# A change to a kernel

A Trainium2 kernel in Tile for eight cores. Each change is traced through the code before it is run; then its result is given, and at the end why.

## The inputs

From the reference program:

~~~python
D_MODEL = 2048
BATCH = 1
SEQ = 1024
DEPTH = 1
CHUNK = 64
HEAD_DIM = 64
N_HEADS = 16
N_KV_HEADS = 2
GROUP = N_HEADS // N_KV_HEADS
ATTN_WIDTH = N_HEADS * HEAD_DIM
KV_WIDTH = N_KV_HEADS * HEAD_DIM
WINDOW = 128
WINDOW_CHUNKS = WINDOW // CHUNK
BAND = WINDOW_CHUNKS * CHUNK
N_BUCKETS = 32
MAX_DISTANCE = 128
CONV_WIDTH = D_MODEL // 2
CONV_K = 3
D_MIX = ATTN_WIDTH + CONV_WIDTH
SPLIT_SIZES = (ATTN_WIDTH, KV_WIDTH, KV_WIDTH, ATTN_WIDTH,
               CONV_WIDTH, CONV_WIDTH, CONV_WIDTH, CONV_WIDTH)
SPLIT_POINTS = tuple(int(s) for s in np.cumsum(SPLIT_SIZES)[:-1])
IN_COLS = int(sum(SPLIT_SIZES))
EPS = 1e-6
NEG = -1e30
kernel_name = "hymba_swa_sink_shortconv_t5bias"
_drawn_inputs = setup_float32
def setup_float32(seed: int = 0) -> dict:
    key = jax.random.key(0)
    ks = jax.random.split(key, 9)
    f32 = jnp.float32
    x = jax.random.normal(ks[0], (BATCH, SEQ, D_MODEL), f32)
    norm_w = 1.0 + 0.02 * jax.random.normal(ks[1], (DEPTH, D_MODEL), f32)
    w_in = jax.random.normal(ks[2], (DEPTH, D_MODEL, IN_COLS), f32) * D_MODEL ** -0.5
    sinks = jax.random.normal(ks[3], (DEPTH, N_HEADS), f32)
    conv_w = jax.random.normal(ks[4], (DEPTH, CONV_K, CONV_WIDTH), f32) * CONV_K ** -0.5
    conv_b = 0.01 * jax.random.normal(ks[5], (DEPTH, CONV_WIDTH), f32)
    w_out = jax.random.normal(ks[6], (DEPTH, D_MIX, D_MODEL), f32) * D_MIX ** -0.5
    rel_bias = 0.5 * jax.random.normal(ks[7], (N_BUCKETS, N_HEADS), f32)
    final_norm_w = 1.0 + 0.02 * jax.random.normal(ks[8], (D_MODEL,), f32)
    return {"x": x, "norm_w": norm_w, "w_in": w_in, "sinks": sinks,
            "conv_w": conv_w, "conv_b": conv_b, "w_out": w_out,
            "rel_bias": rel_bias, "final_norm_w": final_norm_w}
def setup_float32(seed=0):
    import zlib
    import numpy as np
    out = dict(_drawn_inputs(seed))
    spreads = {}
    factors = {'norm_w': 3.449, 'sinks': 64.0, 'conv_b': 61.587, 'final_norm_w': 8.186, 'rel_bias': 5.706}
    for name, (base, spread) in spreads.items():
        noise = np.random.default_rng([zlib.crc32(name.encode()), seed]).standard_normal(out[name].shape)
        drawn = base * np.exp(spread * noise) if base else spread * noise
        out[name] = __import__('jax').numpy.asarray(drawn.astype(out[name].dtype))
    for name, factor in factors.items():
        out[name] = (out[name] * factor).astype(out[name].dtype)
    return out
def setup_inputs():
    return {k: jnp.asarray(v).astype(jnp.bfloat16) for k, v in setup_float32(0).items()}
~~~

## The kernel

This version passes the check below.

~~~python
import math
import numpy as np
import concourse.bass as bass
import concourse.tile as tile
from concourse import mybir
from concourse.masks import make_identity
from concourse.libnrt import PhysicalAddress, get_dma_mask_from_physical, logical_to_physical_core_id
from concourse.kernels.custom_comms.operand import DstId, remote_transfer
BF = mybir.dt.bfloat16
F32 = mybir.dt.float32
ALU = mybir.AluOpType
ACTF = mybir.ActivationFunctionType
AX = mybir.AxisListType
D = 2048
KT = 16
HALO = 64
TOK = 512
EPS = 1e-6
NEG8 = -8e30
def input_shard_spec():
    q = ("core_b", "hbm")
    return {
        "w_out": (None, None, q),
        "sinks": (None, q),
        "conv_w": (None, None, q),
        "conv_b": (None, q),
        "rel_bias": (None, q),
        "final_norm_w": (q,),
    }
def _onehot():
    rel = np.arange(192) - 127
    n = -rel
    half, me = 16, 8
    ret = (n < 0).astype(np.int32) * half
    n = np.abs(n)
    nf = np.maximum(n, 1).astype(np.float32)
    large = me + (np.log(nf / me) / math.log(128 / me) * (half - me)).astype(np.int32)
    large = np.minimum(large, half - 1)
    b = ret + np.where(n < me, n, large).astype(np.int32)
    e = np.zeros((32, 192), np.float32)
    e[b, np.arange(192)] = 8.0
    return e
HALF_GROUP = 4
ENGINES = 16
def _routes(parity):
    phys = [logical_to_physical_core_id(lg, parity, trn_type="TRN2") for lg in range(128)]
    table = {}
    for lg, ps in enumerate(phys):
        chip = lg - lg % 8
        rank = lg % 8
        first = chip + rank - rank % 4
        taken, group = 0, []
        for r in range(first, first + 4):
            pd = phys[r]
            free = get_dma_mask_from_physical(ps, pd) & ~taken
            eng = [e for e in range(ENGINES) if free >> e & 1][:4]
            assert len(eng) == 4
            m = sum(1 << e for e in eng)
            taken |= m
            group.append((pd, m))
        root = phys[chip]
        table[ps] = (rank, group, (root, get_dma_mask_from_physical(ps, root)))
    return table
def kernel(tc, ins, outs):
    nc = tc.nc
    x, w_in = ins["x"], ins["w_in"]
    out = outs[0]
    ET = mybir.EngineType
    routes = [_routes(0), _routes(1)]
    with (
        tc.sbuf_pool(name="sb", bufs=1) as sb,
        tc.sbuf_pool(name="wk", bufs=2) as wk,
        tc.psum_pool(name="ps", bufs=1) as ps,
        tc.tile_pool(name="dr", bufs=1, space=bass.MemoryType.DRAM) as dr,
        tc.manual_schedule(engines={ET.PE, ET.SP, ET.DVE, ET.Activation, ET.Pool}),
    ):
        warm = sb.tile([128, 512], BF, name="warm")
        nc.vector.memset(warm[:], 0.0)
        wps = ps.tile([128, 512], F32, tag="b7", name="wps")
        for _ in range(9):
            nc.tensor.matmul(wps[:], warm[:, 0:128], warm[:], start=True, stop=True)
        params = sb.tile([24, 128], BF, name="params")
        nc.scalar.dma_start(out=params[0:16, :], in_=ins["norm_w"][0].rearrange("(a b) -> a b", a=16))
        nc.scalar.dma_start(out=params[16:22, :], in_=ins["conv_w"][0].rearrange("t (a b) -> (t a) b", a=2))
        nc.scalar.dma_start(out=params[22:24, :], in_=ins["conv_b"][0].rearrange("(a b) -> a b", a=2))
        ident = sb.tile([128, 128], BF, name="ident")
        make_identity(nc, ident[:])
        pid_sp = nc.sync.partition_id()
        half_sp, cq_sp = pid_sp // 4, pid_sp % 4
        pid_g = nc.gpsimd.partition_id()
        cq_g = pid_g % 4
        pid_v = nc.vector.partition_id()
        half_v, cq_v = pid_v // 4, pid_v % 4
        xT = sb.tile([128, KT, HALO + TOK], BF, name="xT")
        Wkv = sb.tile([128, KT, 256], BF, tag="wA", name="Wkv")
        Wq = sb.tile([128, KT, 256], BF, tag="wB", name="Wq")
        Wg = sb.tile([128, KT, 2, 256], BF, tag="wC", name="Wg")
        Wc = sb.tile([128, KT, 3, 256], BF, name="Wc")
        wv = w_in[0].rearrange("(k p) c -> p k c", p=128)
        w5 = w_in[0][:, 1280:6400].rearrange("(k p) (s c) -> p k s c", p=128, s=5)
        csl = bass.ds(cq_sp * 256, 256)
        cslg = bass.ds(cq_g * 256, 256)
        ks = [(0, 1), (1, 2), (2, 4), (4, 8), (8, 12), (12, 16)]
        def load_x(k0, k1):
            nc.sync.dma_start_transpose(
                out=xT[:, k0:k1, HALO:], in_=x[0][bass.ds(half_sp * 512, 512), 128 * k0 : 128 * k1]
            )
        def load_kv(eng, k0, k1):
            eng.dma_start(out=Wkv[:, k0:k1, :], in_=wv[:, k0:k1, 1024:1280])
        load_kv(nc.scalar, 0, 4)
        relb = sb.tile([32, 4], BF, name="relb")
        nc.scalar.dma_start(out=relb[:], in_=ins["rel_bias"][:, :])
        eh = nc.inline_tensor(_onehot(), name="t5_onehot")
        eh_sb = sb.tile([32, 192], F32, name="eh_sb")
        nc.scalar.dma_start(out=eh_sb[:], in_=eh[:, :])
        sink = sb.tile([128, 2], BF, name="sink")
        for gi, (k0, k1) in enumerate(ks):
            if k1 - k0 == 1:
                nc.gpsimd.dma_start(out=Wg[:, k0, :, :], in_=w5[:, k0, 0:5:4, cslg])
            else:
                for s in range(2):
                    nc.gpsimd.dma_start(out=Wg[:, k0:k1, s, :], in_=w5[:, k0:k1, 4 * s, cslg])
            if gi == 1:
                identf = sb.tile([128, 128], F32, name="identf")
                make_identity(nc, identf[:])
        for h in range(2):
            src = ins["sinks"][0].rearrange("(p h) -> h p", h=2)[h : h + 1, :]
            nc.gpsimd.dma_start(out=sink[64 * h : 64 * h + 64, :], in_=src.to_broadcast([64, 2]))
        ones = sb.tile([128, 2], F32, name="ones")
        nc.vector.memset(ones[:], 1.0)
        mhalf = sb.tile([128, 8], F32, name="mhalf")
        nc.vector.memset(mhalf[:], -0.5)
        epsb = sb.tile([128, 1], F32, name="epsb")
        nc.vector.memset(epsb[:], EPS)
        flags = sb.tile([128, 4], F32, name="flags")
        nc.vector.memset(flags[:, 0:1], 0.0)
        nc.vector.memset(flags[:, 1:2], 1.0)
        nc.vector.memset(flags[:, 2:3], NEG8)
        nc.vector.memset(flags[:, 3:4], 0.0)
        keep = sb.tile([128, 1], F32, name="keep")
        nc.vector.tensor_copy(keep[:], flags[:, bass.ds(half_v, 1)])
        negm = sb.tile([128, 1], F32, name="negm")
        nc.vector.tensor_copy(negm[:], flags[:, bass.ds(half_v + 2, 1)])
        pT_ps = ps.tile([128, 24], BF, tag="b7", name="pT_ps")
        nc.tensor.transpose(pT_ps[:], params[:], ident[0:24, 0:24])
        pT = sb.tile([128, 24], F32, name="pT")
        nc.vector.tensor_copy(pT[:], pT_ps[:])
        for gi, (k0, k1) in enumerate(ks):
            load_x(k0, k1)
            nc.sync.dma_start(out=Wq[:, k0:k1, :], in_=wv[:, k0:k1, csl])
            if k0 >= 4:
                load_kv(nc.sync, k0, k1)
            if gi == 4:
                nc.sync.dma_start_transpose(out=xT[:, :, 0:HALO], in_=x[0][bass.ds(half_sp * 448, 64), :])
        relf = sb.tile([32, 4], F32, name="relf")
        t_sb = sb.tile([4, 192], BF, name="t_sb")
        xs0 = sb.tile([128, 2, HALO + TOK], BF, name="xs0")
        xs = [xs0[:, k] if k < 2 else xT[:, k] for k in range(KT)]
        acc = sb.tile([128, HALO + TOK], F32, name="acc")
        wkv = sb.tile([128, KT, 2, 64], BF, name="wkv")
        P1 = [ps.tile([128, TOK], F32, tag=f"b{i}", name=f"p1_{i}") for i in range(7)]
        def lhs1(i, k):
            if i == 0:
                return wkv[:, k, :, :].rearrange("p a b -> p (a b)")
            j = (i - 1) % 2
            if i < 3:
                return Wq[:, k, 128 * j : 128 * j + 128]
            return Wg[:, k, (i - 3) // 2, 128 * j : 128 * j + 128]
        def mm1(i, k):
            nc.tensor.matmul(P1[i][:], lhs1(i, k), xs[k][:, HALO:], start=(k == 0), stop=(k == KT - 1))
        sqs = {}
        def square(k):
            sq = wk.tile([128, TOK], F32, tag="w0", name="sq")
            nc.scalar.activation(sq[:], xT[:, k, HALO:], ACTF.Square)
            sqs[k] = sq
        def scale(k):
            nc.vector.tensor_scalar(xs[k][:, HALO:], xT[:, k, HALO:], pT[:, k : k + 1], None, op0=ALU.mult)
        def accum(k):
            if k == 0:
                nc.vector.tensor_copy(acc[:, HALO:], sqs[k][:])
            else:
                nc.vector.tensor_add(acc[:, HALO:], acc[:, HALO:], sqs[k][:])
        for k0, k1 in [(0, 4)] + ks[3:]:
            nc.vector.tensor_copy(
                wkv[:, k0:k1, :, :],
                Wkv[:, k0:k1, :].rearrange("p k (s h c) -> p k s h c", s=2, h=2)[:, :, :, bass.ds(cq_v // 2, 1), :].rearrange("p k s o c -> p k s (o c)"),
            )
            for k in range(k0, k1):
                square(k)
                scale(k)
                if k >= 1:
                    accum(k - 1)
                if k < 12:
                    for i in (1, 2, 0, 3, 4, 5, 6):
                        mm1(i, k)
                if k == 3:
                    nc.vector.tensor_copy(relf[:], relb[:])
                    t_ps = ps.tile([4, 192], F32, tag="b7", name="t_ps")
                    nc.tensor.matmul(t_ps[:], relf[:], eh_sb[:], start=True, stop=True)
                    nc.vector.tensor_copy(t_sb[:], t_ps[:])
        accum(KT - 1)
        sqh = sb.tile([128, KT, HALO], F32, name="sqh")
        nc.scalar.activation(sqh[:], xT[:, :, 0:HALO], ACTF.Square)
        nc.vector.tensor_tensor(
            xs0[:, :, 0:HALO], xT[:, 0:2, 0:HALO], pT[:, 0:2].unsqueeze(2).to_broadcast([128, 2, HALO]), op=ALU.mult
        )
        nc.vector.tensor_reduce(acc[:, 0:HALO], sqh[:].rearrange("p k t -> p t k"), axis=AX.X, op=ALU.add)
        nc.vector.tensor_tensor(
            xT[:, 2:, 0:HALO], xT[:, 2:, 0:HALO], pT[:, 2:KT].unsqueeze(2).to_broadcast([128, KT - 2, HALO]), op=ALU.mult
        )
        scr = dr.tile([4, 64, 192], BF, name="scr")
        nc.sync.dma_start(out=scr[:], in_=t_sb[:].unsqueeze(1).to_broadcast([4, 64, 192]))
        def load_c(s, k0, k1):
            nc.sync.dma_start(out=Wc[:, k0:k1, s, :], in_=w5[:, k0:k1, 1 + s, csl])
        for k0, k1 in ((0, 8), (8, 16)):
            load_c(0, k0, k1)
        bias = sb.tile([128, 2, 2, 128], BF, name="bias")
        sf = scr[:].rearrange("h i u -> h (i u)")
        for p in range(2):
            for h in range(2):
                src = sf[2 * p + h : 2 * p + h + 1, 63 : 63 + 64 * 191].rearrange("o (i u) -> (o i) u", u=191)[:, 0:128]
                nc.sync.dma_start(out=bias[64 * h : 64 * h + 64, 0, p, :], in_=src)
        for s in (1, 2):
            for k0, k1 in ((0, 8), (8, 16)):
                load_c(s, k0, k1)
        wo = sb.tile([128, KT, 512], BF, name="wo")
        nc.sync.dma_start(out=wo[:], in_=ins["w_out"][0].rearrange("(k p) c -> p k c", p=128))
        xres = sb.tile([128, 4, 512], BF, name="xres")
        nc.sync.dma_start(
            out=xres[:],
            in_=x[0][bass.ds(half_sp * 512, 512), bass.ds(cq_sp * 512, 512)].rearrange("(t p) c -> p t c", p=128),
        )
        fw = sb.tile([128, 512], BF, name="fw")
        nc.sync.dma_start(out=fw[:], in_=ins["final_norm_w"].rearrange("(a b) -> a b", a=1).to_broadcast([128, 512]))
        st = ps.tile([128, 8], F32, tag="b7", name="st")
        blk = [HALO, HALO + 128, HALO + 256, HALO + 384, 0]
        for j, b in enumerate(blk):
            nc.tensor.matmul(st[:, j : j + 1], acc[:, b : b + 128], ones[:, 0:1], start=True, stop=True, skip_group_check=True)
        r = sb.tile([128, 5], F32, name="r")
        nc.vector.tensor_scalar(r[:], st[:, 0:5], 1.0 / D, EPS, op0=ALU.mult, op1=ALU.add)
        nc.gpsimd.tensor_tensor(r[:], r[:], mhalf[:, 0:5], op=ALU.pow)
        bias0 = sb.tile([128, 2, 2, 128], BF, name="bias0")
        nc.vector.tensor_copy(bias[:, 1, :, :], bias[:, 0, :, :])
        nc.vector.tensor_copy(bias0[:], bias[:])
        nc.vector.tensor_scalar(bias0[:, 0, :, 0:64], bias[:, 0, :, 0:64], negm[:], None, op0=ALU.add)
        sinkf = sb.tile([128, 2], F32, name="sinkf")
        nc.vector.tensor_copy(sinkf[:], sink[:])
        for i in (0, 1):
            for k in range(12, KT):
                mm1(i, k)
        RB = sb.tile([128, HALO + TOK], F32, name="RB")
        RBp = ps.tile([128, TOK], F32, tag="b7", name="RBp")
        for j in range(4):
            nc.tensor.matmul(RBp[:, 128 * j : 128 * j + 128], r[:, j : j + 1].to_broadcast([128, 128]), identf[:], start=True, stop=True, skip_group_check=True)
        nc.scalar.copy(RB[:, HALO:], RBp[:])
        for k in range(12, KT):
            mm1(2, k)
        hb = ps.tile([128, 2, HALO], F32, tag="b7", name="hb")
        nc.tensor.matmul(hb[:, 0, :], r[:, 4:5].to_broadcast([128, 128]), identf[:, 0:HALO], start=True, stop=True, skip_group_check=True)
        for k in range(KT):
            nc.tensor.matmul(hb[:, 1, :], lhs1(0, k), xs[k][:, 0:HALO], start=(k == 0), stop=(k == KT - 1), skip_group_check=True)
        nc.scalar.copy(RB[:, 0:HALO], hb[:, 0, :])
        for i in (3, 4, 5, 6):
            for k in range(12, KT):
                mm1(i, k)
        kvT = sb.tile([128, HALO + TOK], BF, name="kvT")
        kT2 = sb.tile([128, HALO + TOK], BF, name="kT2")
        nc.vector.tensor_mul(kvT[:, HALO:], P1[0][:], RB[:, HALO:])
        qT = []
        for p in range(2):
            t = sb.tile([128, TOK], BF, name=f"qT{p}")
            nc.vector.tensor_mul(t[:], P1[1 + p][:], RB[:, HALO:])
            qT.append(t)
        nc.vector.tensor_mul(kvT[:, 0:HALO], hb[:, 1, :], RB[:, 0:HALO])
        nc.scalar.copy(kT2[64:128, :], kvT[0:64, :])
        sg = [sb.tile([128, TOK], BF, name=f"sg{i}") for i in range(4)]
        gss = {}
        def presilu(i):
            gs = wk.tile([128, TOK], F32, tag=f"gs{i % 2}", name="gs")
            nc.vector.tensor_mul(gs[:], P1[3 + i][:], RB[:, HALO:])
            th = sb.tile([128, TOK], F32, name=f"th{i}")
            nc.scalar.activation(th[:], gs[:], ACTF.Tanh, scale=0.5)
            gss[i] = (gs, th)
        def gate(i):
            gs, th = gss[i]
            nc.vector.scalar_tensor_tensor(sg[i][:], th[:], 1.0, gs[:], op0=ALU.add, op1=ALU.mult)
        RB2 = sb.tile([128, HALO + TOK], F32, name="RB2")
        yr = [
            sb.tile([128, 8, 516], BF, tag="wA", name="yr0"),
            sb.tile([128, 8, 516], BF, tag="wB", name="yr1"),
        ]
        yr23 = sb.tile([128, 2, 8, 516], BF, tag="wC", name="yr23")
        nc.gpsimd.memset(yr[0][:], 0.0)
        nc.gpsimd.memset(yr[1][:], 0.0)
        nc.gpsimd.memset(yr23[:], 0.0)
        yv = [yr[0][:], yr[1][:], yr23[:, 0], yr23[:, 1]]
        ysend = sb.tile([128, 4, 516], BF, name="ysend")
        nc.gpsimd.memset(ysend[:, :, 512:516], 0.0)
        v_sb = sb.tile([128, 8, 64], BF, name="v_sb")
        PT = sb.tile([128, 16, 128], BF, name="PT")
        sst = {}
        def scores(s, bank):
            S = ps.tile([128, 2, 2, 128], F32, tag=bank, name="S")
            bt = bias0 if s == 0 else bias
            nc.tensor.matmul(S[:], ident[:], bt[:], start=True, stop=False, skip_group_check=True)
            for c in range(2):
                n = 2 * s + c
                for p in range(2):
                    for h in range(2):
                        r_ = slice(64 * h, 64 * h + 64)
                        kt = kvT if h == 0 else kT2
                        nc.tensor.matmul(
                            S[r_, c, p, :], qT[p][r_, 64 * n : 64 * n + 64], kt[r_, 64 * n : 64 * n + 128],
                            start=False, stop=True, skip_group_check=True,
                        )
            sst[s] = S
        def smax(s):
            S = sst[s]
            mx = wk.tile([128, 2, 2], F32, name="mx")
            nc.vector.tensor_reduce(mx[:], S[:], axis=AX.X, op=ALU.max)
            mm = wk.tile([128, 2, 2], F32, name="mm")
            nc.vector.scalar_tensor_tensor(
                mm[:], mx[:], 0.125, sinkf[:].unsqueeze(1).to_broadcast([128, 2, 2]), op0=ALU.mult, op1=ALU.max
            )
            nm = wk.tile([128, 2, 2], F32, name="nm")
            nc.vector.tensor_scalar(nm[:], mm[:], -1.0, None, op0=ALU.mult)
            sd = wk.tile([128, 2, 2], F32, name="sd")
            nc.vector.tensor_tensor(sd[:], sinkf[:].unsqueeze(1).to_broadcast([128, 2, 2]), mm[:], op=ALU.subtract)
            es = sb.tile([128, 2, 2], F32, name=f"es{s}")
            den = sb.tile([128, 2, 2], F32, name=f"den{s}")
            E = wk.tile([128, 2, 2, 128], F32, tag="w0", name="E")
            for c in range(2):
                for p in range(2):
                    nc.scalar.activation(
                        E[:, c, p, :], S[:, c, p, :], ACTF.Exp, scale=0.125,
                        bias=nm[:, c, p : p + 1], accum_out=den[:, c, p : p + 1],
                    )
            nc.scalar.activation(es[:], sd[:], ACTF.Exp)
            sst[s] = (E, den, es)
        def snorm(s):
            E, den, es = sst[s]
            nc.vector.tensor_add(den[:], den[:], es[:])
            nc.vector.reciprocal(den[:], den[:])
            Pn = wk.tile([128, 2, 2, 128], BF, name="Pn")
            nc.vector.tensor_tensor(Pn[:], E[:], den[:].unsqueeze(3).to_broadcast([128, 2, 2, 128]), op=ALU.mult)
            sst[s] = Pn
        def transp(s, bank):
            pt_ps = ps.tile([128, 4, 128], BF, tag=bank, name="pt_ps")
            for i in range(4):
                nc.tensor.transpose(pt_ps[:, i, :], sst[s][:, i // 2, i % 2, :], ident[:])
            nc.scalar.copy(PT[:, 4 * s : 4 * s + 4, :], pt_ps[:])
        m_at = sb.tile([128, 2, TOK], BF, name="m_at")
        m_cA = sb.tile([128, 2, 256], BF, name="m_cA")
        m_cB = [sb.tile([128, 256], BF, name=f"m_cB{j}") for j in range(2)]
        r_at = sb.tile([128, 4, 2, TOK], BF, name="r_at")
        r_cA = sb.tile([128, 4, 2, 256], BF, name="r_cA")
        r_cB = [sb.tile([128, 4, 256], BF, name=f"r_cB{j}") for j in range(2)]
        def values(p, bank):
            O = ps.tile([128, TOK], F32, tag=bank, name=f"O{p}")
            for n in range(8):
                for h in range(2):
                    nc.tensor.matmul(
                        O[64 * h : 64 * h + 64, 64 * n : 64 * n + 64], v_sb[:, n, :], PT[:, 2 * n + p, 64 * h : 64 * h + 64],
                        start=True, stop=True, skip_group_check=True,
                    )
            nc.vector.scalar_tensor_tensor(m_at[:, p, :], O[:], 0.5, sg[p][:], op0=ALU.mult, op1=ALU.mult)
        u = [sb.tile([128, 2 + TOK], F32, name=f"u{j}") for j in range(2)]
        class Conv:
            def __init__(self, part, j, dst):
                self.part, self.j, self.dst = part, j, dst
                self.t0 = HALO + 256 * part
                self.lo = self.t0 - 2 if part == 0 else self.t0
                self.nt = 258 if part == 0 else 256
            def mm(self, i):
                a, n = (self.t0, 256) if i == 2 else (self.lo, self.nt)
                t = ps.tile([128, 258], F32, tag=f"b{3 + i}", name="cps")
                for k in range(KT):
                    nc.tensor.matmul(t[:, 0:n], Wc[:, k, i, 128 * self.j : 128 * self.j + 128], xs[k][:, a : a + n], start=(k == 0), stop=(k == KT - 1))
                return t
            def h(self):
                hp = self.mm(0)
                self.hs = wk.tile([128, 258], F32, name="hs")
                nc.vector.tensor_mul(self.hs[:, 0 : self.nt], hp[:, 0 : self.nt], RB2[:, self.lo : self.lo + self.nt])
            def zpre(self):
                self.z = wk.tile([128, 256], F32, name="z")
                b0 = 256 * self.part
                nc.vector.tensor_mul(self.z[:], RB[:, self.t0 : self.t0 + 256], sg[2 + self.j][:, b0 : b0 + 256])
            def c(self):
                j, b0 = self.j, 256 * self.part
                cp = self.mm(1)
                o = self.lo - HALO + 2
                nc.vector.tensor_mul(u[j][:, o : o + self.nt], self.hs[:, 0 : self.nt], cp[:, 0 : self.nt])
                if self.part == 0:
                    nc.vector.tensor_scalar(u[j][:, 0:2], u[j][:, 0:2], keep[:], None, op0=ALU.mult)
                cw = lambda t: pT[:, 16 + 2 * t + j : 17 + 2 * t + j]
                y = wk.tile([128, 256], F32, name="y")
                nc.scalar.activation(y[:], u[j][:, b0 : b0 + 256], ACTF.Identity, scale=cw(0), bias=pT[:, 22 + j : 23 + j])
                nc.vector.scalar_tensor_tensor(y[:], u[j][:, b0 + 1 : b0 + 257], cw(1), y[:], op0=ALU.mult, op1=ALU.add)
                nc.vector.scalar_tensor_tensor(y[:], u[j][:, b0 + 2 : b0 + 258], cw(2), y[:], op0=ALU.mult, op1=ALU.add)
                nc.vector.scalar_tensor_tensor(self.z[:], y[:], 0.5, self.z[:], op0=ALU.mult, op1=ALU.mult)
            def b(self):
                bp = self.mm(2)
                nc.vector.tensor_mul(self.dst, bp[:, 0:256], self.z[:])
        def lhs2(kk, T):
            t0 = 128 * T
            if kk < 8:
                return r_at[:, kk // 2, kk % 2, t0 : t0 + 128]
            a, j = (kk - 8) % 4, (kk - 8) // 4
            if T < 2:
                return r_cA[:, a, j, t0 : t0 + 128]
            return r_cB[j][:, a, t0 - 256 : t0 - 128]
        def wrow(kk):
            if kk < 8:
                return kk
            return 8 + 2 * ((kk - 8) % 4) + (kk - 8) // 4
        def proj(T, c0, c1, bank):
            n = c1 - c0
            op = ps.tile([128, 512], F32, tag=bank, name=f"op{T}")
            for kk in range(KT):
                nc.tensor.matmul(op[:, 0:n], lhs2(kk, T), wo[:, wrow(kk), c0:c1], start=(kk == 0), stop=(kk == KT - 1))
            yf = wk.tile([128, 512], F32, tag="gs0", name="yf")
            nc.vector.tensor_add(yf[:, 0:n], op[:, 0:n], xres[:, T, c0:c1])
            junk = wk.tile([128, 512], F32, tag="w2", name="junk")
            ss = wk.tile([128, 1], F32, name="ss")
            nc.scalar.activation(junk[:, 0:n], yf[:, 0:n], ACTF.Square, accum_out=ss[:])
            nc.vector.tensor_mul(ysend[:, T, c0:c1], yf[:, 0:n], fw[:, c0:c1])
            return ss
        def sums(T, ss):
            nc.vector.tensor_copy(ysend[:, T, 512:513], ss[:])
            nc.vector.tensor_tensor(ysend[:, T, 513:514], ss[:], ysend[:, T, 512:513], op=ALU.subtract)
        def final(T, act):
            tot = wk.tile([128, 2], F32, name="tot")
            nc.vector.tensor_reduce(tot[:], yv[T][:, :, 512:514].rearrange("p (h a) o -> p h a o", h=2), axis=AX.XY, op=ALU.add)
            rs = wk.tile([128, 2], F32, name="rs")
            nc.scalar.activation(rs[:], tot[:], ACTF.Sqrt, scale=1.0 / D, bias=epsb[:])
            nc.vector.reciprocal(rs[:], rs[:])
            for h in range(2):
                o = yv[T][:, 4 * h : 4 * h + 4, 0:512]
                if act:
                    nc.scalar.activation(o, o, ACTF.Copy, scale=rs[:, h : h + 1])
                else:
                    nc.vector.tensor_scalar(o, o, rs[:, h : h + 1], None, op0=ALU.mult)
                nc.sync.dma_start(out=out[0][512 * h + 128 * T : 512 * h + 128 * T + 128, :].rearrange("p (a c) -> p a c", a=4), in_=o)
        with tc.collective(
            replica_groups=[list(range(8))],
            shared_outs=[r_at[:], r_cA[:], r_cB[0][:], r_cB[1][:], yr[0][:], yr[1][:], yr23[:]],
            sems=9,
        ) as cc:
            def group_send(pieces):
                for arm in tc.SwitchCoreId([ET.Pool], n=256):
                    rank, group, _ = routes[arm.node_id_4 & 1][arm.pa.phys]
                    for s, src, dst in pieces:
                        transfers = []
                        for pd, m in group:
                            pa = PhysicalAddress.from_phys(pd)
                            transfers.append(remote_transfer(
                                dst_ids=[DstId(rid=pa.rid, pnc=pa.pnc)], dma_engine_mask=m,
                                remote_sem=cc.sems[s].sem, src=src, dst=dst[:, rank % 4],
                            ))
                        cc.remote_dma_fused(transfers)
                for s, src, dst in pieces:
                    cc.wait_inc(cc.sems[s], ENGINES, acquire=[dst])
            def root_send(pieces):
                for arm in tc.SwitchCoreId([ET.Pool], n=256):
                    table = routes[arm.node_id_4 & 1]
                    rank, _, (pd, m) = table[arm.pa.phys]
                    pa = PhysicalAddress.from_phys(pd)
                    for s, src, dst in pieces:
                        cc.remote_dma_fused([remote_transfer(
                            dst_ids=[DstId(rid=pa.rid, pnc=pa.pnc)], dma_engine_mask=m,
                            remote_sem=cc.sems[s].sem, src=src, dst=dst[:, rank],
                        )])
                        if rank == 0:
                            got = sum(bin(v[2][1]).count("1") for v in table.values() if v[2][0] == pd)
                            cc.wait_inc(cc.sems[s], got, acquire=[dst])
            A0, A1 = Conv(0, 0, m_cA[:, 0, :]), Conv(0, 1, m_cA[:, 1, :])
            B0, B1 = Conv(1, 0, m_cB[0][:]), Conv(1, 1, m_cB[1][:])
            presilu(0)
            scores(0, "b7")
            smax(0)
            presilu(1)
            scores(1, "b0")
            smax(1)
            presilu(2)
            nc.vector.tensor_mul(RB2[:], RB[:], RB[:])
            scores(2, "b1")
            snorm(0)
            smax(2)
            presilu(3)
            scores(3, "b2")
            gate(2)
            A0.h()
            snorm(1)
            smax(3)
            A0.zpre()
            A0.c()
            snorm(2)
            gate(3)
            A0.b()
            vt_ps = ps.tile([128, 8, 128], BF, tag="b6", name="vt_ps")
            for n in range(8):
                nc.tensor.transpose(vt_ps[:, n, :], kvT[:, 64 * n : 64 * n + 128], ident[:])
            nc.scalar.copy(v_sb[:], vt_ps[:, :, 64:128])
            transp(0, "b7")
            transp(1, "b0")
            snorm(3)
            A1.h()
            gate(0)
            A1.zpre()
            A1.c()
            gate(1)
            A1.b()
            transp(2, "b1")
            transp(3, "b2")
            values(0, "b6")
            values(1, "b7")
            B0.h()
            B0.zpre()
            B0.c()
            B0.b()
            group_send([(1, m_cA[:], r_cA[:]), (0, m_at[:], r_at[:]), (2, m_cB[0][:], r_cB[0][:])])
            sums(0, proj(0, 0, 512, "b0"))
            root_send([(4, ysend[:, 0], yv[0])])
            B1.h()
            B1.zpre()
            B1.c()
            B1.b()
            group_send([(3, m_cB[1][:], r_cB[1][:])])
            final(0, False)
            sums(1, proj(1, 0, 512, "b1"))
            root_send([(5, ysend[:, 1], yv[1])])
            sums(2, proj(2, 0, 512, "b2"))
            root_send([(6, ysend[:, 2], yv[2])])
            final(1, False)
            sa = proj(3, 0, 256, "b6")
            sb_ = proj(3, 256, 512, "b7")
            nc.vector.tensor_add(sb_[:], sa[:], sb_[:])
            sums(3, sb_)
            root_send([(7, ysend[:, 3, 0:256], yv[3][:, :, 0:256]), (8, ysend[:, 3, 256:516], yv[3][:, :, 256:516])])
            final(2, True)
            final(3, False)
~~~

## The check

Each version is built for the chip and then run in the instruction-level simulator with its race detector on. The run must end, and the outputs must be finite and agree with the reference within bounds. A version can fail by a data race, a semaphore race, a deadlock, NaN or inf, wrong values, a read of memory that it has not written, or a refusal by the build. The simulator fills memory that was never written with NaN and refuses most reads of bytes that still belong to an earlier tile. Tile gives a tile its slot at its first write; tiles of one tag take their slots in the order in which the code first writes them, while other ready work may be reordered; a deadlock over slots is found when the kernel is built. The race detector takes semaphore waits and drains, with what follows from them, as order. Queue order serves between TensorE's matmuls and transposes, except in the row-tile case below; on another engine it does not order a compute instruction's write after an earlier compute instruction's read, whatever the distance. It also counts as data races, when nothing orders them, two engines on one PSUM bank and 32-partition quadrant, reads included; two matmuls from different row tiles of one tiling mode into one bank and quadrant; and two Pool instructions in which different Q7 cores both read or both write the same 16 partitions, the cores being counted from each operand's start partition. A wait on an engine's compute instruction covers its earlier compute instructions. Most reads of SBUF or PSUM bytes last written under another tensor's name are refused, padding included.

## Change 1, to the kernel above

~~~diff
--- before.py
+++ after.py
@@ -114,15 +114,16 @@
         eh_sb = sb.tile([32, 192], F32, name="eh_sb")
         nc.scalar.dma_start(out=eh_sb[:], in_=eh[:, :])
         sink = sb.tile([128, 2], BF, name="sink")
-        for gi, (k0, k1) in enumerate(ks):
+        def load_g(eng, k0, k1, cs):
             if k1 - k0 == 1:
-                nc.gpsimd.dma_start(out=Wg[:, k0, :, :], in_=w5[:, k0, 0:5:4, cslg])
+                eng.dma_start(out=Wg[:, k0, :, :], in_=w5[:, k0, 0:5:4, cs])
             else:
                 for s in range(2):
-                    nc.gpsimd.dma_start(out=Wg[:, k0:k1, s, :], in_=w5[:, k0:k1, 4 * s, cslg])
-            if gi == 1:
-                identf = sb.tile([128, 128], F32, name="identf")
-                make_identity(nc, identf[:])
+                    eng.dma_start(out=Wg[:, k0:k1, s, :], in_=w5[:, k0:k1, 4 * s, cs])
+        for k0, k1 in ks[:3]:
+            load_g(nc.gpsimd, k0, k1, cslg)
+        identf = sb.tile([128, 128], F32, name="identf")
+        make_identity(nc, identf[:])
         for h in range(2):
             src = ins["sinks"][0].rearrange("(p h) -> h p", h=2)[h : h + 1, :]
             nc.gpsimd.dma_start(out=sink[64 * h : 64 * h + 64, :], in_=src.to_broadcast([64, 2]))
@@ -145,13 +146,14 @@
         nc.tensor.transpose(pT_ps[:], params[:], ident[0:24, 0:24])
         pT = sb.tile([128, 24], F32, name="pT")
         nc.vector.tensor_copy(pT[:], pT_ps[:])
-        for gi, (k0, k1) in enumerate(ks):
+        def load_group(k0, k1):
             load_x(k0, k1)
             nc.sync.dma_start(out=Wq[:, k0:k1, :], in_=wv[:, k0:k1, csl])
             if k0 >= 4:
                 load_kv(nc.sync, k0, k1)
-            if gi == 4:
-                nc.sync.dma_start_transpose(out=xT[:, :, 0:HALO], in_=x[0][bass.ds(half_sp * 448, 64), :])
+                load_g(nc.sync, k0, k1, csl)
+        for k0, k1 in ks[:4]:
+            load_group(k0, k1)
         relf = sb.tile([32, 4], F32, name="relf")
         t_sb = sb.tile([4, 192], BF, name="t_sb")
         xs0 = sb.tile([128, 2, HALO + TOK], BF, name="xs0")
@@ -180,7 +182,31 @@
                 nc.vector.tensor_copy(acc[:, HALO:], sqs[k][:])
             else:
                 nc.vector.tensor_add(acc[:, HALO:], acc[:, HALO:], sqs[k][:])
+        def halo():
+            sqh = sb.tile([128, KT, HALO], F32, name="sqh")
+            nc.scalar.activation(sqh[:], xT[:, :, 0:HALO], ACTF.Square)
+            nc.vector.tensor_tensor(
+                xs0[:, :, 0:HALO], xT[:, 0:2, 0:HALO], pT[:, 0:2].unsqueeze(2).to_broadcast([128, 2, HALO]), op=ALU.mult
+            )
+            nc.vector.tensor_tensor(
+                xT[:, 2:, 0:HALO], xT[:, 2:, 0:HALO], pT[:, 2:KT].unsqueeze(2).to_broadcast([128, KT - 2, HALO]), op=ALU.mult
+            )
+            nc.vector.tensor_reduce(acc[:, 0:HALO], sqh[:].rearrange("p k t -> p t k"), axis=AX.X, op=ALU.add)
+        scr = dr.tile([4, 64, 192], BF, name="scr")
+        bias = sb.tile([128, 2, 2, 128], BF, name="bias")
         for k0, k1 in [(0, 4)] + ks[3:]:
+            if k0 == 4:
+                load_group(8, 12)
+                nc.sync.dma_start_transpose(out=xT[:, :, 0:HALO], in_=x[0][bass.ds(half_sp * 448, 64), :])
+                nc.sync.dma_start(out=scr[:], in_=t_sb[:].unsqueeze(1).to_broadcast([4, 64, 192]))
+                load_group(12, 16)
+                sf = scr[:].rearrange("h i u -> h (i u)")
+                for p in range(2):
+                    for h in range(2):
+                        src = sf[2 * p + h : 2 * p + h + 1, 63 : 63 + 64 * 191].rearrange("o (i u) -> (o i) u", u=191)[:, 0:128]
+                        nc.sync.dma_start(out=bias[64 * h : 64 * h + 64, 0, p, :], in_=src)
+            if k0 == 12:
+                halo()
             nc.vector.tensor_copy(
                 wkv[:, k0:k1, :, :],
                 Wkv[:, k0:k1, :].rearrange("p k (s h c) -> p k s h c", s=2, h=2)[:, :, :, bass.ds(cq_v // 2, 1), :].rearrange("p k s o c -> p k s (o c)"),
@@ -199,28 +225,9 @@
                     nc.tensor.matmul(t_ps[:], relf[:], eh_sb[:], start=True, stop=True)
                     nc.vector.tensor_copy(t_sb[:], t_ps[:])
         accum(KT - 1)
-        sqh = sb.tile([128, KT, HALO], F32, name="sqh")
-        nc.scalar.activation(sqh[:], xT[:, :, 0:HALO], ACTF.Square)
-        nc.vector.tensor_tensor(
-            xs0[:, :, 0:HALO], xT[:, 0:2, 0:HALO], pT[:, 0:2].unsqueeze(2).to_broadcast([128, 2, HALO]), op=ALU.mult
-        )
-        nc.vector.tensor_reduce(acc[:, 0:HALO], sqh[:].rearrange("p k t -> p t k"), axis=AX.X, op=ALU.add)
-        nc.vector.tensor_tensor(
-            xT[:, 2:, 0:HALO], xT[:, 2:, 0:HALO], pT[:, 2:KT].unsqueeze(2).to_broadcast([128, KT - 2, HALO]), op=ALU.mult
-        )
-        scr = dr.tile([4, 64, 192], BF, name="scr")
-        nc.sync.dma_start(out=scr[:], in_=t_sb[:].unsqueeze(1).to_broadcast([4, 64, 192]))
         def load_c(s, k0, k1):
             nc.sync.dma_start(out=Wc[:, k0:k1, s, :], in_=w5[:, k0:k1, 1 + s, csl])
-        for k0, k1 in ((0, 8), (8, 16)):
-            load_c(0, k0, k1)
-        bias = sb.tile([128, 2, 2, 128], BF, name="bias")
-        sf = scr[:].rearrange("h i u -> h (i u)")
-        for p in range(2):
-            for h in range(2):
-                src = sf[2 * p + h : 2 * p + h + 1, 63 : 63 + 64 * 191].rearrange("o (i u) -> (o i) u", u=191)[:, 0:128]
-                nc.sync.dma_start(out=bias[64 * h : 64 * h + 64, 0, p, :], in_=src)
-        for s in (1, 2):
+        for s in range(3):
             for k0, k1 in ((0, 8), (8, 16)):
                 load_c(s, k0, k1)
         wo = sb.tile([128, KT, 512], BF, name="wo")
@@ -274,28 +281,22 @@
         nc.vector.tensor_mul(kvT[:, 0:HALO], hb[:, 1, :], RB[:, 0:HALO])
         nc.scalar.copy(kT2[64:128, :], kvT[0:64, :])
         sg = [sb.tile([128, TOK], BF, name=f"sg{i}") for i in range(4)]
-        gss = {}
-        def presilu(i):
+        def silu(i):
             gs = wk.tile([128, TOK], F32, tag=f"gs{i % 2}", name="gs")
             nc.vector.tensor_mul(gs[:], P1[3 + i][:], RB[:, HALO:])
-            th = sb.tile([128, TOK], F32, name=f"th{i}")
-            nc.scalar.activation(th[:], gs[:], ACTF.Tanh, scale=0.5)
-            gss[i] = (gs, th)
-        def gate(i):
-            gs, th = gss[i]
-            nc.vector.scalar_tensor_tensor(sg[i][:], th[:], 1.0, gs[:], op0=ALU.add, op1=ALU.mult)
+            nc.scalar.activation(sg[i][:], gs[:], ACTF.Silu)
         RB2 = sb.tile([128, HALO + TOK], F32, name="RB2")
         yr = [
             sb.tile([128, 8, 516], BF, tag="wA", name="yr0"),
             sb.tile([128, 8, 516], BF, tag="wB", name="yr1"),
         ]
         yr23 = sb.tile([128, 2, 8, 516], BF, tag="wC", name="yr23")
-        nc.gpsimd.memset(yr[0][:], 0.0)
-        nc.gpsimd.memset(yr[1][:], 0.0)
-        nc.gpsimd.memset(yr23[:], 0.0)
+        nc.gpsimd.tensor_mul(RB2[:], RB[:], RB[:])
         yv = [yr[0][:], yr[1][:], yr23[:, 0], yr23[:, 1]]
         ysend = sb.tile([128, 4, 516], BF, name="ysend")
         nc.gpsimd.memset(ysend[:, :, 512:516], 0.0)
+        for t in yv:
+            nc.gpsimd.memset(t[:, :, 512:516], 0.0)
         v_sb = sb.tile([128, 8, 64], BF, name="v_sb")
         PT = sb.tile([128, 16, 128], BF, name="PT")
         sst = {}
@@ -328,7 +329,7 @@
             nc.vector.tensor_tensor(sd[:], sinkf[:].unsqueeze(1).to_broadcast([128, 2, 2]), mm[:], op=ALU.subtract)
             es = sb.tile([128, 2, 2], F32, name=f"es{s}")
             den = sb.tile([128, 2, 2], F32, name=f"den{s}")
-            E = wk.tile([128, 2, 2, 128], F32, tag="w0", name="E")
+            E = wk.tile([128, 2, 2, 128], F32, tag="w0" if s < 2 else "w2", name="E")
             for c in range(2):
                 for p in range(2):
                     nc.scalar.activation(
@@ -342,28 +343,30 @@
             nc.vector.tensor_add(den[:], den[:], es[:])
             nc.vector.reciprocal(den[:], den[:])
             Pn = wk.tile([128, 2, 2, 128], BF, name="Pn")
-            nc.vector.tensor_tensor(Pn[:], E[:], den[:].unsqueeze(3).to_broadcast([128, 2, 2, 128]), op=ALU.mult)
+            nc.gpsimd.tensor_tensor(Pn[:], E[:], den[:].unsqueeze(3).to_broadcast([128, 2, 2, 128]), op=ALU.mult)
             sst[s] = Pn
         def transp(s, bank):
             pt_ps = ps.tile([128, 4, 128], BF, tag=bank, name="pt_ps")
             for i in range(4):
                 nc.tensor.transpose(pt_ps[:, i, :], sst[s][:, i // 2, i % 2, :], ident[:])
             nc.scalar.copy(PT[:, 4 * s : 4 * s + 4, :], pt_ps[:])
-        m_at = sb.tile([128, 2, TOK], BF, name="m_at")
+        m_at = [sb.tile([128, 2, 256], BF, name=f"m_at{t}") for t in range(2)]
         m_cA = sb.tile([128, 2, 256], BF, name="m_cA")
         m_cB = [sb.tile([128, 256], BF, name=f"m_cB{j}") for j in range(2)]
-        r_at = sb.tile([128, 4, 2, TOK], BF, name="r_at")
+        r_at = [sb.tile([128, 4, 2, 256], BF, name=f"r_at{t}") for t in range(2)]
         r_cA = sb.tile([128, 4, 2, 256], BF, name="r_cA")
         r_cB = [sb.tile([128, 4, 256], BF, name=f"r_cB{j}") for j in range(2)]
-        def values(p, bank):
-            O = ps.tile([128, TOK], F32, tag=bank, name=f"O{p}")
-            for n in range(8):
-                for h in range(2):
-                    nc.tensor.matmul(
-                        O[64 * h : 64 * h + 64, 64 * n : 64 * n + 64], v_sb[:, n, :], PT[:, 2 * n + p, 64 * h : 64 * h + 64],
-                        start=True, stop=True, skip_group_check=True,
-                    )
-            nc.vector.scalar_tensor_tensor(m_at[:, p, :], O[:], 0.5, sg[p][:], op0=ALU.mult, op1=ALU.mult)
+        def values(t, bank):
+            O = ps.tile([128, 2, 256], F32, tag=bank, name=f"O{t}")
+            for n in range(4 * t, 4 * t + 4):
+                for p in range(2):
+                    for h in range(2):
+                        nc.tensor.matmul(
+                            O[64 * h : 64 * h + 64, p, 64 * n - 256 * t : 64 * n - 256 * t + 64], v_sb[:, n, :], PT[:, 2 * n + p, 64 * h : 64 * h + 64],
+                            start=True, stop=True, skip_group_check=True,
+                        )
+            for p in range(2):
+                nc.vector.tensor_mul(m_at[t][:, p, :], O[:, p, :], sg[p][:, 256 * t : 256 * t + 256])
         u = [sb.tile([128, 2 + TOK], F32, name=f"u{j}") for j in range(2)]
         class Conv:
             def __init__(self, part, j, dst):
@@ -382,9 +385,9 @@
                 self.hs = wk.tile([128, 258], F32, name="hs")
                 nc.vector.tensor_mul(self.hs[:, 0 : self.nt], hp[:, 0 : self.nt], RB2[:, self.lo : self.lo + self.nt])
             def zpre(self):
-                self.z = wk.tile([128, 256], F32, name="z")
+                self.z = sb.tile([128, 256], F32, name=f"z{self.part}{self.j}")
                 b0 = 256 * self.part
-                nc.vector.tensor_mul(self.z[:], RB[:, self.t0 : self.t0 + 256], sg[2 + self.j][:, b0 : b0 + 256])
+                nc.gpsimd.tensor_mul(self.z[:], RB[:, self.t0 : self.t0 + 256], sg[2 + self.j][:, b0 : b0 + 256])
             def c(self):
                 j, b0 = self.j, 256 * self.part
                 cp = self.mm(1)
@@ -397,14 +400,14 @@
                 nc.scalar.activation(y[:], u[j][:, b0 : b0 + 256], ACTF.Identity, scale=cw(0), bias=pT[:, 22 + j : 23 + j])
                 nc.vector.scalar_tensor_tensor(y[:], u[j][:, b0 + 1 : b0 + 257], cw(1), y[:], op0=ALU.mult, op1=ALU.add)
                 nc.vector.scalar_tensor_tensor(y[:], u[j][:, b0 + 2 : b0 + 258], cw(2), y[:], op0=ALU.mult, op1=ALU.add)
-                nc.vector.scalar_tensor_tensor(self.z[:], y[:], 0.5, self.z[:], op0=ALU.mult, op1=ALU.mult)
+                nc.vector.tensor_mul(self.z[:], y[:], self.z[:])
             def b(self):
                 bp = self.mm(2)
                 nc.vector.tensor_mul(self.dst, bp[:, 0:256], self.z[:])
         def lhs2(kk, T):
             t0 = 128 * T
             if kk < 8:
-                return r_at[:, kk // 2, kk % 2, t0 : t0 + 128]
+                return r_at[T // 2][:, kk // 2, kk % 2, t0 % 256 : t0 % 256 + 128]
             a, j = (kk - 8) % 4, (kk - 8) // 4
             if T < 2:
                 return r_cA[:, a, j, t0 : t0 + 128]
@@ -428,7 +431,7 @@
         def sums(T, ss):
             nc.vector.tensor_copy(ysend[:, T, 512:513], ss[:])
             nc.vector.tensor_tensor(ysend[:, T, 513:514], ss[:], ysend[:, T, 512:513], op=ALU.subtract)
-        def final(T, act):
+        def final(T):
             tot = wk.tile([128, 2], F32, name="tot")
             nc.vector.tensor_reduce(tot[:], yv[T][:, :, 512:514].rearrange("p (h a) o -> p h a o", h=2), axis=AX.XY, op=ALU.add)
             rs = wk.tile([128, 2], F32, name="rs")
@@ -436,15 +439,12 @@
             nc.vector.reciprocal(rs[:], rs[:])
             for h in range(2):
                 o = yv[T][:, 4 * h : 4 * h + 4, 0:512]
-                if act:
-                    nc.scalar.activation(o, o, ACTF.Copy, scale=rs[:, h : h + 1])
-                else:
-                    nc.vector.tensor_scalar(o, o, rs[:, h : h + 1], None, op0=ALU.mult)
+                nc.vector.tensor_scalar(o, o, rs[:, h : h + 1], None, op0=ALU.mult)
                 nc.sync.dma_start(out=out[0][512 * h + 128 * T : 512 * h + 128 * T + 128, :].rearrange("p (a c) -> p a c", a=4), in_=o)
         with tc.collective(
             replica_groups=[list(range(8))],
-            shared_outs=[r_at[:], r_cA[:], r_cB[0][:], r_cB[1][:], yr[0][:], yr[1][:], yr23[:]],
-            sems=9,
+            shared_outs=[r_at[0][:], r_at[1][:], r_cA[:], r_cB[0][:], r_cB[1][:], yr[0][:], yr[1][:], yr23[:]],
+            sems=10,
         ) as cc:
             def group_send(pieces):
                 for arm in tc.SwitchCoreId([ET.Pool], n=256):
@@ -475,27 +475,25 @@
                             cc.wait_inc(cc.sems[s], got, acquire=[dst])
             A0, A1 = Conv(0, 0, m_cA[:, 0, :]), Conv(0, 1, m_cA[:, 1, :])
             B0, B1 = Conv(1, 0, m_cB[0][:]), Conv(1, 1, m_cB[1][:])
-            presilu(0)
+            silu(0)
             scores(0, "b7")
             smax(0)
-            presilu(1)
+            silu(1)
             scores(1, "b0")
+            silu(2)
             smax(1)
-            presilu(2)
-            nc.vector.tensor_mul(RB2[:], RB[:], RB[:])
             scores(2, "b1")
+            silu(3)
+            for cv in (A0, A1, B0, B1):
+                cv.zpre()
+            smax(2)
+            scores(3, "b2")
             snorm(0)
-            smax(2)
-            presilu(3)
-            scores(3, "b2")
-            gate(2)
             A0.h()
             snorm(1)
             smax(3)
-            A0.zpre()
             A0.c()
             snorm(2)
-            gate(3)
             A0.b()
             vt_ps = ps.tile([128, 8, 128], BF, tag="b6", name="vt_ps")
             for n in range(8):
@@ -505,37 +503,32 @@
             transp(1, "b0")
             snorm(3)
             A1.h()
-            gate(0)
-            A1.zpre()
+            values(0, "b6")
             A1.c()
-            gate(1)
             A1.b()
             transp(2, "b1")
             transp(3, "b2")
-            values(0, "b6")
+            B0.h()
             values(1, "b7")
-            B0.h()
-            B0.zpre()
             B0.c()
             B0.b()
-            group_send([(1, m_cA[:], r_cA[:]), (0, m_at[:], r_at[:]), (2, m_cB[0][:], r_cB[0][:])])
+            group_send([(0, m_at[0][:], r_at[0][:]), (1, m_cA[:], r_cA[:]), (9, m_at[1][:], r_at[1][:]), (2, m_cB[0][:], r_cB[0][:])])
             sums(0, proj(0, 0, 512, "b0"))
             root_send([(4, ysend[:, 0], yv[0])])
             B1.h()
-            B1.zpre()
             B1.c()
             B1.b()
             group_send([(3, m_cB[1][:], r_cB[1][:])])
-            final(0, False)
+            final(0)
             sums(1, proj(1, 0, 512, "b1"))
             root_send([(5, ysend[:, 1], yv[1])])
             sums(2, proj(2, 0, 512, "b2"))
             root_send([(6, ysend[:, 2], yv[2])])
-            final(1, False)
+            final(1)
             sa = proj(3, 0, 256, "b6")
             sb_ = proj(3, 256, 512, "b7")
             nc.vector.tensor_add(sb_[:], sa[:], sb_[:])
             sums(3, sb_)
             root_send([(7, ysend[:, 3, 0:256], yv[3][:, :, 0:256]), (8, ysend[:, 3, 256:516], yv[3][:, :, 256:516])])
-            final(2, True)
-            final(3, False)
+            final(2)
+            final(3)
~~~

### Trace

1. The diff, hunk by hunk.
   - Wg loads: `load_g`; Pool issues `ks[:3]` (k 0..3), and SP issues the rest inside `load_group`. `identf` follows.
   - SP loads: `ks[:4]` come first. Groups (8,12) and (12,16), the halo transpose, `scr` and the `bias` reads move into the k loop at `k0 == 4`.
   - `halo()` runs at `k0 == 12`.
   - `load_c` covers all s in one loop.
   - `silu` replaces `presilu`/`gate`; the `th` tiles go.
   - `RB2` moves to Pool. The `yr` memsets shrink to `t[:, :, 512:516]`.
   - E uses tag w0 for s<2, else w2. The Pn multiply goes to Pool.
   - `m_at`/`r_at` split by token half; `values(t, bank)` covers 4 chunks.
   - z becomes four `sb` tiles, written on Pool. The 0.5 factors go.
   - `final` always uses DVE. `sems=10`, with semaphore 9 for the second `r_at` half. The order of calls changes.

2. Wg coverage. Pool: (0,1), (1,2), (2,4). SP: `if k0 >= 4` for (4,8), (8,12), (12,16). Together these are k 0..15, both s, each written once. Wkv has 0..3 from the scalar queue and the rest from SP. All the bytes `mm1` reads are written.

3. Can SP stall on `scr`? Its source `t_sb` is written at `k == 3` of the first trip, by a DVE copy that follows PE's `t_ps` matmul. That matmul needs `relb`, `eh_sb` (scalar queue) and the k 0..3 matmuls, whose loads SP issued before. Only loads for k≥8 sit near or behind the wait, and they are first used in the trip from k0=8. No cycle forms. `bias` reads `scr` after its write in code order, which Tile tracks through DRAM.

4. `halo()` at k0=12. `sqh` reads the raw halo on ACT before DVE scales `xT[:, 2:, 0:HALO]` in place; the write-after-read is a tracked dependency. Halo columns 0..63 are disjoint from `HALO:`. `acc[:, 0:HALO]` is written before the `st` matmuls for b=0, and `xs0` halo before `hb`. All sixteen halo rows come from one transposing DMA on SP, so the later (12,16) load is not needed. Nothing is read early.

5. Arithmetic of `silu`. Formerly sg = (tanh(g/2)+1)·g, with 0.5 applied in `values` and in `Conv.c`. That product equals g·sigmoid(g), so Silu without 0.5 gives the same value. Both 0.5 sites were removed, in `values` and `c`. The Trainium skill's ScalarE page lists Silu among the activation functions. Values agree up to rounding.

6. Pool operands. `RB2`, `z` and `Pn` read RB, sg, E and den, all SBUF; none touches PSUM. `RB2` follows both RB copies in the code. The four `zpre` calls follow `silu(2)` and `silu(3)`, which write sg[2] and sg[3]. All start at partition 0 and cover 128, so each Q7 core stays on its own partitions.

7. Could Pn slots deadlock? Pn has 2 slots. Pool's `Pn(2)` waits for `transp(0)` on PE. Ahead of that PE has scores(3), A0's matmuls on b3, b4, b5, and `vt_ps` on b6. These wait on DVE and ACT releases of P1 banks, issued by the four `silu` calls, and none waits on Pn(2). `Pn(3)` waits likewise for `transp(1)`. E(2) and E(3) take the two w2 slots and `junk` takes them later, after `snorm` has read them. The order drains.

8. `values`. t=0: n 0..3, reading PT[0..7], which transp(0) and transp(1) wrote. t=1: n 4..7, PT[8..15], from transp(2) and transp(3), called before. Column index 64n−256t runs 0..192. O is 2·256·4 = 2048 bytes, one bank. h selects disjoint quadrants with K=128, so row tiles do not differ. b6 is reused after the `v_sb` copy, b7 after transp(0)'s copy.

9. `lhs2`: T=0 takes r_at[0] columns 0..127, T=1 128..255, T=2 r_at[1] 0..127, T=3 t0=384, 384%256=128. Semaphore indices 0..9 are each used by one piece; each group piece waits for 4 senders × 4 engines = 16 = `ENGINES`. SBUF shrinks: four `th` tiles of 2 KiB leave, and z grows by 2 KiB.

10. The `yr` tiles. `yr[0]` has tag wA, shared with Wkv in a `bufs=1` pool; `yr[1]` shares wB with Wq, `yr23` wC with Wg. Formerly `nc.gpsimd.memset(yr[0][:], 0.0)` wrote all of it. Now only columns 512..515 of each of the eight ranks are written. Who writes columns 0..511? Only `root_send`, with `dst=dst[:, rank]` and target `root = phys[chip]`. Every core sends to the root, and only `if rank == 0` waits. On ranks 1..7 nothing arrives in yr.

11. Does a non-root core skip `final`? `final(0)` is called outside any `SwitchCoreId` arm, so all eight cores run it. The `tensor_reduce` reads 512:514, zeros on rank 3, say; rs = 1/sqrt(EPS), finite. Next, `o = yv[T][:, 4 * h : 4 * h + 4, 0:512]` is read by `nc.vector.tensor_scalar(o, o, rs...)`. On rank 3, with T=0 and h=0, that reads yr0 elements 0..511 of rank slot 0, bytes 0..1023 of the wA slot. Their last writer was the Wkv load, under the name Wkv. Such a read is refused.

12. Could anything else cover these bytes? `shared_outs` names the tiles and `acquire=[dst]` stands only in the rank 0 arm; neither is a printed write of data on ranks 1..7. `r_at` and `r_cA` differ: every core of a group of four receives all four slots. On the root, eight senders fill all 516 columns, pieces 7 and 8 covering 0:256 and 256:516. So only non-root cores are hit, at each T.

13. Weighing. The loads, slots, banks, Silu arithmetic and new semaphore close. The narrowed memset leaves columns 0..511 of yr holding weight bytes on seven cores, while `final` reads them there on every schedule. The forecast is a refused read of another tile's data, first met at `final(0)` on a non-root core.

Verdict before the run: it reads memory that it has not written, or goes out of bounds (chance of passing: 8 in 100).

### Result

The version read memory that it had not written, or went out of bounds.

~~~text
concourse.bass_interp.WorkerFailure: Worker process crashed during simulation: 2 (exit code 1), 3 (exit code 1), 4 (exit code 1), 5 (exit code 1), 6 (exit code 1), 7 (exit code 1), 8 (exit code 1)
Worker 2 raised RuntimeError: Attempt to read data for sbuf tensor yr0_472 (id: 64) accessed memory that's potentially conflicting with
- Wkv_135 (line 95, id: 10)
(The other workers' errors are in this exception's `raised`, and on stderr.)
~~~

## Trying a fix

Steps 10 and 11 found it: workers 2 to 8 are the non-root cores, yr0 (id 64) is `yr[0]`, and Wkv (id 10) left its data in slot wA. A repair can write columns 0..511 of all four `yv` views on every core.

~~~diff
--- before.py
+++ after.py
@@ -297,5 +297,5 @@
         nc.gpsimd.memset(ysend[:, :, 512:516], 0.0)
         for t in yv:
-            nc.gpsimd.memset(t[:, :, 512:516], 0.0)
+            nc.gpsimd.memset(t[:, :, :], 0.0)
         v_sb = sb.tile([128, 8, 64], BF, name="v_sb")
         PT = sb.tile([128, 16, 128], BF, name="PT")
~~~

The four views cover yr0, yr1 and yr23 entirely, so `final` on a non-root core reads zeros times a finite factor. The memsets keep their Pool position, slots and waits, and start at partition 0. No space is added. The remaining risk is a race or a wrong value in the moved Pool work, which the early crash could have hidden; the trace's checks of slots, banks and Silu make that unlikely. Chance of passing: 85 in 100.

The patched version passed the check.

The run confirms that full memsets of all four `yv` views let `final` run on every core; the patched version was not run on a chip. This cures the fault: seven cores now scale and store zeros. It gives up only the narrowed memset and its smaller Pool writes; the moved loads, Silu, Pool multiplies and split `r_at` stay. No other slot-sharing tile in the printed lines needs the same mend.

## Why change 1 failed

Rule, from the check's text: most reads of SBUF or PSUM bytes last written under another tensor's name are refused. In the passing kernel the whole-tile memsets of `yr[0]`, `yr[1]` and `yr23` protected the multiply in `final` on ranks 1 to 7; on rank 0 the arriving pieces write those columns.

By the code, a chip would run the failing version through on those cores, scaling and storing leftover bytes, while rank 0 gets all eight pieces: only the checker objects (not run).

The trace in hindsight. The cause is the one the trace reached, decided in steps 10 and 11.

Step 7 is false in "DVE and ACT releases of P1 banks, issued by the four `silu` calls": P1 is read by DVE alone there, and bank b2, which `scores(3)` takes, is released by the `qT` multiply, not by a `silu`. Step 3's "Only loads for k≥8 sit near or behind the wait" leaves out the halo transpose, the `bias` reads and the `Wc`, `wo`, `xres` and `fw` loads; its conclusion stands. Step 3 is also false in "the k 0..3 matmuls, whose loads SP issued before": SP issued only the `xT` and `Wq` parts, while `Wkv` for k 0..3 came from the scalar queue and `Wg` for k 0..3 from Pool. Step 13's "columns 0..511 of yr holding weight bytes" is too wide: the `yr` tiles are longer than the weights, so the end of the last rank slot in `yr0`, `yr1` and `yr23` holds none.

The result settles step 12's doubt: neither `shared_outs` nor `acquire` makes the bytes readable on the other ranks. The trace named no second fault, and none showed once the first was gone. The patched version keeps the moved loads, `halo()` and Silu, so those closures stand for that run.

To carry over. When a full-tile memset is narrowed, list, core by core, who writes the remaining bytes before each read, including cores that receive no remote data yet still run the shared tail.
